# A change to a kernel

A Trainium2 kernel in raw Bass for eight cores. Each change is traced through the code before it is run; then its result is given, and at the end why.

## The inputs

From the reference program:

~~~python
D_MODEL = 1024
BATCH = 8
SEQ = 2048
DEPTH = 1
DEC_BATCH = 128
DEC_SEQ = 8
PAST_LEN = 16384
D_INNER = 2 * D_MODEL
HEAD_DIM = 64
N_HEADS = D_INNER // HEAD_DIM
N_GROUPS = 8
HEADS_PER_GROUP = N_HEADS // N_GROUPS
D_STATE = 128
CONV_W = 4
CONV_DIM = D_INNER + 2 * N_GROUPS * D_STATE
CHUNK = 128
POOL_DIM = D_MODEL
POOL_WINDOWS = (2, 4, 8, 16)
N_POOL_GROUPS = len(POOL_WINDOWS)
POOL_GC = POOL_DIM // N_POOL_GROUPS
POOL_BUF = max(POOL_WINDOWS) - 1
N_BRANCH = 2
IN_DIM = D_INNER + CONV_DIM + N_HEADS + POOL_DIM + N_BRANCH * D_MODEL
D_FF = 2816
PLE_DIM = 256
EPS = 1e-6
def setup_inputs(seed: int = 0) -> dict:
    key = jax.random.key(seed)
    ks = iter(jax.random.split(key, 48))
    f32 = jnp.float32
    nrm = lambda shape, s: jax.random.normal(next(ks), shape, f32) * s
    gain = lambda shape: 1.0 + nrm(shape, 0.02)
    d = {}
    d['x_prompt'] = nrm((BATCH, SEQ, D_MODEL), 1.0)
    d['x_sample'] = nrm((DEC_BATCH, DEC_SEQ, D_MODEL), 1.0)
    d['state_ssm'] = nrm((DEPTH, DEC_BATCH, N_HEADS, HEAD_DIM, D_STATE), 0.1)
    d['state_conv'] = nrm((DEPTH, DEC_BATCH, CONV_W - 1, CONV_DIM), 1.0)
    d['state_pool'] = nrm((DEPTH, DEC_BATCH, POOL_BUF, POOL_DIM), 1.0)
    d['p_prompt'] = nrm((DEPTH, BATCH, SEQ, PLE_DIM), 1.0)
    d['p_sample'] = nrm((DEPTH, DEC_BATCH, DEC_SEQ, PLE_DIM), 1.0)
    d['norm_ffn1'] = gain((DEPTH, D_MODEL))
    d['w_ffn1_gu'] = nrm((DEPTH, D_MODEL, 2 * D_FF), D_MODEL ** -0.5)
    d['w_ffn1_down'] = nrm((DEPTH, D_FF, D_MODEL), D_FF ** -0.5)
    d['norm_mix'] = gain((DEPTH, D_MODEL))
    d['w_in'] = nrm((DEPTH, D_MODEL, IN_DIM), D_MODEL ** -0.5)
    d['conv_w'] = nrm((DEPTH, CONV_W, CONV_DIM), CONV_W ** -0.5)
    d['conv_b'] = nrm((DEPTH, CONV_DIM), 0.01)
    dt0 = jnp.exp(jax.random.uniform(next(ks), (DEPTH, N_HEADS), f32,
                                     minval=math.log(1e-3), maxval=math.log(1e-1)))
    d['dt_bias'] = dt0 + jnp.log(-jnp.expm1(-dt0))
    d['a_log'] = jnp.log(jax.random.uniform(next(ks), (DEPTH, N_HEADS), f32, minval=1.0, maxval=16.0))
    d['d_skip'] = gain((DEPTH, N_HEADS))
    d['norm_ssd'] = gain((DEPTH, D_INNER))
    d['w_ssd_out'] = nrm((DEPTH, D_INNER, D_MODEL), D_INNER ** -0.5)
    d['w_pool_group'] = nrm((DEPTH, N_POOL_GROUPS, POOL_GC, POOL_GC), POOL_GC ** -0.5)
    d['pool_scale'] = gain((DEPTH, POOL_DIM))
    d['w_pool_out'] = nrm((DEPTH, POOL_DIM, D_MODEL), POOL_DIM ** -0.5)
    d['w_o'] = nrm((DEPTH, D_MODEL, D_MODEL), D_MODEL ** -0.5)
    d['norm_ffn2'] = gain((DEPTH, D_MODEL))
    d['w_ffn2_gu'] = nrm((DEPTH, D_MODEL, 2 * D_FF), D_MODEL ** -0.5)
    d['w_ffn2_down'] = nrm((DEPTH, D_FF, D_MODEL), D_FF ** -0.5)
    d['norm_ple'] = gain((DEPTH, D_MODEL))
    d['w_ple_gate'] = nrm((DEPTH, D_MODEL, D_MODEL), D_MODEL ** -0.5)
    d['w_ple'] = nrm((DEPTH, PLE_DIM, D_MODEL), PLE_DIM ** -0.5)
    d['norm_final'] = gain((D_MODEL,))
    return d
~~~

## The kernel

This version passes the check below. Parts that the changes do not touch are left out, as marked.

~~~python
import numpy as np
from contextlib import ExitStack
import concourse.bass as bass
import concourse.mybir as mybir
from concourse.bass_utils import run_bass_kernel_spmd
F32 = mybir.dt.float32
BF16 = mybir.dt.bfloat16
AF = mybir.ActivationFunctionType
ALU = mybir.AluOpType
NT = 1152
NTOK = 2176
EPS = 1e-6
# ... lines 13 to 15 left out
ALL = (0, 1, 2, 3, 4, 5, 6, 7)
# ... lines 17 to 20 left out
        self.lo, self.n, self.sample = lo, n, sample
# ... lines 22 to 26 left out
        self.first, self.last = s == 0, s == 1
        self.col0 = s * 1024
        self.nt = 1152 if s else 1024
        self.ts = [(lo, min(512, self.nt - lo)) for lo in range(0, self.nt, 512)]
# ... lines 31 to 36 left out
        self.sb, self.g, self.part = sb, g, part
        self.n, self.nch, self.lo, self.sample = part.n, part.nch, part.lo, part.sample
# ... lines 39 to 74 left out
def slot_plan():
    at, holder, turn = {}, {}, 0
# ... lines 77 to 96 left out
class Count:
# ... lines 98 to 101 left out
    def up(self, *events):
        self.n += self.step
        for e in events:
            self.new[e] = self.n
        return self.sem
    def at(self, event):
# ... lines 108 to 112 left out
    def wait_ge(self, count, event):
        v = count.at(event)
        if self.seen.get(count.sem.name, 0) < v:
            self.seen[count.sem.name] = v
            self.e.wait_ge(count.sem, v)
# ... lines 118 to 129 left out
    for gi, w in enumerate((2, 4, 8, 16)):
# ... lines 131 to 135 left out
class K:
    def __init__(self, nc, es, told):
# ... lines 138 to 142 left out
        def sb(name, shape, dt=F32):
            return es.enter_context(nc.sbuf_tensor("sb_" + name, list(shape), dt))
# ... lines 145 to 154 left out
        self.pool0 = din("pool0", [128, 8, 368])
        self.vec_d = din("vec", [128, 240]); self.s96_d = din("s96", [96, 2])
        self.cst = {k: din("c_" + k, list(v.shape)) for k, v in _consts().items()}
        self.o_ssm_p = dout("o_ssm_p", [128, 8, 256]); self.o_conv_p = dout("o_conv_p", [128, 96]); self.o_pool_p = dout("o_pool_p", [128, 120])
        self.o_ssm_s = dout("o_ssm_s", [128, 8, 16, 256]); self.o_conv_s = dout("o_conv_s", [128, 8, 4 * 176]); self.o_pool_s = dout("o_pool_s", [128, 8, 368])
        self.hscr = nc.dram_tensor("hscr", [128, 8, NT], F32).ap()
        self.ident_b = sb("ident_b", [128, 128], BF16); self.ident_f = sb("ident_f", [32, 32])
        self.one1024 = sb("one1024", [128, 128], BF16); self.one256 = sb("one256", [128, 128], BF16)
        self.farp = sb("farp", [128, 128]); self.fars = sb("fars", [128, 128])
        self.cms = sb("cms", [96, 128]); self.ic16 = sb("ic16", [128, 64]); self.rowsel = sb("rowsel", [128, 16])
        self.sel = sb("sel", [96, 32], BF16)
# ... lines 166 to 172 stand in the diff
        self.xn = sb("xn", [128, 8, NT], BF16)
        wsl = [sb("wsl%d" % i, [128, 8, 512], BF16) for i in range(4)]
        NA, NB, NR = 36864, 50688, 54272
        arena = es.enter_context(nc.sbuf_tensor("sb_arena", [128, (NA + NB + NR) // 2], BF16))
        def carve(off, shape, dt=F32):
            free = int(np.prod(shape)) * (2 if dt == BF16 else 4)
            assert off + free <= NA + NB + NR
            ap = arena[:, off // 2:(off + free) // 2]
            if dt != BF16:
                ap = ap.bitcast(dt)
            if len(shape) == 2:
                ap = ap.rearrange("p (a b) -> p a b", a=shape[0])
            elif len(shape) == 3:
                ap = ap.rearrange("p (a b c) -> p a b c", a=shape[0], b=shape[1])
            return ap
        A, B, R = 0, NA, NA + NB
        BT = B + 36864
# ... lines 190 to 197 left out
        self.y_all = carve(B, [16, NT], BF16)
# ... lines 199 to 204 left out
        self.pre16 = carve(R + 35328, [4, 516], BF16)
# ... lines 206 to 208 left out
        self.sq2s = carve(R + 53280, [2, 128], BF16)
        self.Sv = carve(A, [3, 256]); self.ST16 = carve(A + 3072, [4, 256], BF16); self.y2 = carve(A + 5120, [2, 512])
        self.S0 = [carve(A + 9216 + i * 4096, [4, 256]) for i in range(3)]; self.S16 = [carve(A + 21504 + i * 2048, [4, 256], BF16) for i in range(2)]
        self.Bm = [carve(A + 25600 + i * 1024, [4, 128], BF16) for i in range(2)]; self.pre_s = carve(A + 27648, [4, 176])
        self.sel2 = carve(A + 30464, [4, 64], BF16); self.epms = carve(A + 30976, [256])
        self.xcs = [carve(A + 32000 + i * 1024, [4, 128], BF16) for i in range(2)]; self.szs = [carve(A + 34048 + i * 1024, [2, 128]) for i in range(2)]
        self.xws = carve(A + 36096, [256], BF16); self.y2s = carve(BT + 12288, [2, 128]); self.B_tms = carve(BT + 13312, [1, 128], BF16)
        self.cv = self.lbs
        self.rx = carve(B, [512]); self.ax = carve(B + 2048, [512]); self.ex = carve(B + 4096, [512]); self.dt = carve(B + 6144, [512])
        self.dtA = carve(B + 8192, [512]); self.acs = carve(B + 10240, [512]); self.seg = carve(B + 12288, [512]); self.lnd = carve(B + 14336, [512])
# ... lines 219 to 225 stand in the diff
        self.bank = [es.enter_context(nc.psum_tensor("bank%d" % i, [128, 512], F32)) for i in range(8)]
        self.counts = {}
        def count(name, step=1):
            c = Count(es.enter_context(nc.semaphore(name)), None if told is None else told[name], step)
            self.counts[name] = c
            return c
        self.mm_done = count("mm_done"); self.act_done = count("act_done")
        self.dve_done = count("dve_done"); self.pool_done = count("pool_done")
# ... lines 234 to 242 left out
        self.pool0_in = [count("pool0_in%d" % i, 16) for i in range(2)]
        self.pool_out = count("pool_out", 16)
# ... lines 245 to 249 left out
    def take(self, pe, name, ring=ALL):
        turn = self.rings.get(ring, 0)
        own = ring[turn % len(ring)]
        self.rings[ring] = turn + 1
        if self.holder[own] is not None and self.told is not None:
            before = ('out', self.holder[own])
            pe.wait_ge(self.act_done if before in self.act_done.told else self.dve_done, before)
        self.holder[own] = name
        self.at_bank[name] = own
        return self.bank[own]
    def of(self, name):
        return self.bank[self.at_bank[name]]
def head_halves(t):
    return t[:, :, 0:4:3, :]
def pe_program(k, e):
    pe = Lane(e)
    mm_done, act_done, dve_done, pool_done = k.mm_done, k.act_done, k.dve_done, k.pool_done
    def mm(out, l, r, start=True, stop=True):
        return e.matmul(out, l, r, start=start, stop=stop)
    def slab(s, w, q=0):
        n = SLOT[s, w][0]
        if (s, w) in FIRST:
            pe.wait_ge(k.w_first[2 * q + FIRST.index((s, w))], 'in')
        else:
            pe.wait_ge(k.wld[n], (s, w))
        return k.wsl[n]
    def norm(sb, nm, t, ring=ALL):
# ... lines 277 to 313 left out
        lo, n, c = part.lo, part.n, (sb.s, part.c0)
# ... lines 315 to 337 left out
        s, g, u, n, lo = un.sb.s, un.g, un.u, un.n, un.lo
# ... lines 339 to 349 left out
    def conv(un):
# ... lines 351 to 389 left out
        u, n, lo, g = un.u, un.n, un.lo, un.g
# ... lines 391 to 395 left out
        u, n, lo = un.u, un.n, un.lo
# ... lines 397 to 401 left out
        u, lo, g = un.u, un.lo, un.g
# ... lines 403 to 420 left out
    def y_sum(un):
        u = un.u
        xc = k.xc[un.i % 2]
        for pr in range(2):
            p = k.take(pe, ('y', u, pr), k.narrow)
            for c in range(4):
                cs = slice(c * 128, (c + 1) * 128)
# ... lines 428 to 431 left out
        for pr in range(2):
            p = k.take(pe, ('yo', u, pr), k.narrow)
            pe.wait_ge(act_done, ('ST16', u))
            for c in range(4):
                cs = slice(c * 128, (c + 1) * 128)
                i = mm(p[:, cs], k.ST16[:, c, pr * 128:(pr + 1) * 128], xc[:, 3, cs])
            i.then_inc(mm_done.up(('yo', u, pr)), 1)
# ... lines 439 to 446 left out
    def y_state(un, q):
# ... lines 448 to 454 left out
        i.then_inc(mm_done.up(('yo', un.g, q), ('y', u)), 1)
        pe.wait_ge(pool_done, ('Bm', un.g, q))
        pe.wait_ge(dve_done, ('xw', u))
        for b in (0, 2):
            pd = k.take(pe, ('dS', u, q, b), k.narrow if q % 2 else k.dense)
            for bb in range(2):
                i = mm(pd[:, bb * 256:(bb + 1) * 256], k.Bm[q % 2][:, b + bb, :], k.xws[:, :])
            i.then_inc(mm_done.up(('dS', u, q, b)), 1)
    def group_norm(un):
        u, n = un.u, un.n
        sq = k.sq2s if un.sample else k.sq2
        p = k.take(pe, ('nsum', u), k.narrow)
        for j in range(2):
# ... lines 468 to 473 stand in the diff
        k.dense, k.narrow = (0, 1, 2), (3, 4, 5, 6) if sb.s else (3, 4, 5, 6, 7)
        pe.wait_ge(k.const_in, 'all')
# ... lines 476 to 478 left out
        for i in range(len(units) + 2 + sb.s):
# ... lines 480 to 508 left out
                dt_turn(sb, sb.parts[i])
            if i == 1 and sb.s:
# ... lines 511 to 516 stand in the diff
                group_norm(s3)
            if s1:
                y_state(s1, 0)
# ... lines 520 to 527 left out
            if s1:
                y_state(s1, 1)
            if s2:
# ... lines 531 to 546 stand in the diff
        for dc in range(2):
            for t, (lo, n) in enumerate(sb.ts):
                p = k.take(pe, ('pg', s, 2 * gi + dc, t))
                for cc in range(2):
                    pe.wait_ge(dve_done, ('pooled', s, 2 * gi + cc))
                    i = mm(p[:, 0:n], w[:, 2 * gi + cc, dc * 128:(dc + 1) * 128], k.pooled[:, cc, lo:lo + n], cc == 0, cc == 1)
                i.then_inc(mm_done.up(('pg', s, 2 * gi + dc, t), ('used', s, ('pg',))), 1)
    def merge_a(sb, q):
        s = sb.s
        for c in range(2):
            mi = 2 * q + c
            for t, (lo, n) in enumerate(sb.ts):
# ... lines 559 to 565 left out
                for j in range(16):
                    for un in sb.units[j // 2 * 2:j // 2 * 2 + 2]:
                        pe.wait_ge(dve_done, ('y_all', un.u, j % 2))
                        if un.smp:
                            pe.wait_ge(dve_done, ('y_all', un.smp.u, j % 2))
                    i = mm(p[:, 0:n], w[:, j % 8, j // 8 * 256 + c * 128:j // 8 * 256 + (c + 1) * 128], k.y_all[:, j, lo:lo + n], j == 0, j == 15)
                i.then_inc(mm_done.up(('a', s, mi, t), ('used', s, ('so', q))), 1)
# ... lines 573 to 586 left out
    def out_proj(sb):
        s = sb.s
        for ct in range(2):
            for t, (lo, n) in enumerate(sb.ts):
                for m in range(4):
                    p = k.take(pe, ('o', s, ct * 4 + m, t))
                    w = slab(s, ('o', ct))
                    for j in range(8):
                        pe.wait_ge(dve_done, ('merged', s, j, t))
                        i = mm(p[:, 0:n], w[:, j, m * 128:(m + 1) * 128], k.merged[:, j, lo:lo + n], j == 0, j == 7)
                    i.then_inc(mm_done.up(('o', s, ct * 4 + m, t), ('used', s, ('o', ct))), 1)
                    if ct == 1 and t and m == 1:
                        norm(sb, 'ffn2', t - 1)
    def ple(sb):
        s = sb.s
        nxt = SBS[s + 1] if s == 0 else None
        for t, (lo, n) in enumerate(sb.ts):
            for ct in range(2):
                for m in range(4):
# ... lines 606 to 608 left out
                    for j in range(8):
                        pe.wait_ge(dve_done, ('xn', s, 'ple', t, j))
                        i = mm(p[:, 0:n], w[:, j, m * 128:(m + 1) * 128], k.xnP[:, j, lo:lo + n], j == 0, j == 7)
                    i.then_inc(mm_done.up(('plg', s, mi, t), ('used', s, ('plg', ct))), 1)
# ... lines 613 to 617 left out
                    i.then_inc(mm_done.up(('ple', s, mi, t), ('used', s, ('ple',))), 1)
# ... lines 619 to 623 left out
                        norm(sb, 'final', t - 1)
    pe.wait_ge(dve_done, 'setup')
    norm(SBS[0], 'ffn1', 0)
# ... lines 627 to 633 stand in the diff
        for gi in (2, 1, 0):
            pool_g(sb, gi)
        for q in range(4):
# ... lines 637 to 641 left out
def act_program(k, e):
    act = Lane(e)
    mm_done, act_done, dve_done, pool_done = k.mm_done, k.act_done, k.dve_done, k.pool_done
    squares = []
    def norm(sb, nm, t, src, ready):
        s, (lo, n) = sb.s, sb.ts[t]
# ... lines 648 to 655 left out
        if len(squares) > 1:
            act.wait_ge(dve_done, ('xn',) + squares[-2][1:] + (7,))
        e.activation(k.rs[:, 0:n], k.of(name)[:, 0:n], AF.Ln, bias=k.eps[:]).then_inc(act_done.up(('ln', s, nm, t), ('out', name)), 1)
# ... lines 659 to 674 left out
    def dt_one(sb, part):
# ... lines 676 to 680 left out
        p = k.of(('dt', c))
        e.activation(k.ax[0:96, 0:n], p[0:96, 0:n], AF.Abs, bias=k.s96[:, 0:1]).then_inc(act_done.up(('ax', c)), 1)
        e.activation(k.rx[0:96, 0:n], p[0:96, 0:n], AF.Relu, bias=k.s96[:, 0:1]).then_inc(act_done.up(('rx', c), ('out', ('dt', c))), 1)
# ... lines 684 to 690 stand in the diff
        e.activation(k.lnd[0:96, 0:n], k.dt[0:96, 0:n], AF.Ln).then_inc(act_done.up(('lnd', c)), 1)
        act.wait_ge(dve_done, ('seg', c))
        e.activation(k.seg[0:96, 0:n], k.seg[0:96, 0:n], AF.Exp).then_inc(act_done.up(('ds', c)), 1)
# ... lines 694 to 701 left out
    def pre(un, js):
        u, n = un.u, un.n
        if un.sample:
            j = js[0]
            act.wait_ge(mm_done, ('proj', u, j + 1))
            act.wait_ge(k.cst0_in, ('cst0', un.g))
# ... lines 708 to 710 left out
        for j in js:
# ... lines 712 to 714 left out
            if last_tokens(un):
                e.copy(k.ctail[:, un.idx[j], :], p[:, 509:512]).then_inc(act_done.up(('ctail', un.g)), 1)
            e.copy(k.pre16[:, j, 3:3 + n], p[:, 0:n]).then_inc(act_done.up(('pre', u, j), ('out', ('proj', u, j))), 1)
    def to_tokens(un):
# ... lines 719 to 721 left out
        e.copy(head_halves(k.x_tm[:, :]), k.of(('x_tm', u))[:, :].bitcast(BF16)[:, 0:1024].rearrange("p (c e d) -> p c e d", c=8, e=2)).then_inc(
# ... lines 723 to 816 left out
    def silu_x(un):
        u, n = un.u, un.n
        b = un.sb.units[un.i - 2] if un.i >= 2 and not un.sample else None
        if un.sample:
            act.wait_ge(dve_done, ('cv', u))
            if un.g >= 2:
                act.wait_ge(dve_done, ('yd', (1, un.g - 2, 2)))
                act.wait_ge(mm_done, ('yo', un.g - 2, 3))
# ... lines 825 to 827 left out
        for j in range(4):
            act.wait_ge(mm_done, ('conv', u, j))
            if b:
                act.wait_ge(dve_done, ('yd', b.u, 1))
# ... lines 832 to 837 stand in the diff
            act.wait_ge(k.const_in, 'all')
            act.wait_ge(k.vec_in, 'vec')
            e.activation(k.A96[:], k.s96[:, 1:2], AF.Exp).then_inc(act_done.up('A96'), 1)
        dt_one(sb, sb.parts[0])
        for i in range(len(units) + 2 + sb.s):
# ... lines 843 to 861 left out
            if s1:
                decay_w(s1)
# ... lines 864 to 869 stand in the diff
                pre(un, (2, 3))
            if s0:
# ... lines 872 to 893 left out
            if s0:
                silu_x(s0)
# ... lines 896 to 926 stand in the diff
            m = 2 * gi + dc
            for t, (lo, n) in enumerate(sb.ts):
                act.wait_ge(mm_done, ('pg', s, m, t))
                e.activation(k.pooled2[:, m, lo:lo + n], k.of(('pg', s, m, t))[:, 0:n], AF.Copy, scale=k.vec[:, VC['pscale'] + m:VC['pscale'] + m + 1]).then_inc(
                    act_done.up(('pooled2', s, m, t), ('out', ('pg', s, m, t))), 1)
    tanhs = []
    def merge(sb):
        s = sb.s
        for mi in range(8):
            for t, (lo, n) in enumerate(sb.ts):
                for what, done in (('ga', 'gs'), ('gb', 't1')):
# ... lines 938 to 947 left out
        for t, (lo, n) in enumerate(sb.ts):
# ... lines 949 to 965 left out
    for t in range(2):
        norm(SBS[0], 'ffn1', t, k.h, lambda j: act.wait_ge(k.xld[t], ('x', 0, t)))
# ... lines 968 to 974 stand in the diff
        for gi in (2, 1, 0):
            pool_g(sb, gi)
# ... lines 977 to 983 left out
def last_unit(sb):
    return sb.units[-1].smp.u if sb.s else sb.units[-1].u
# ... lines 986 to 988 left out
def dve_program(k, e):
    dve = Lane(e)
    mm_done, act_done, dve_done, pool_done = k.mm_done, k.act_done, k.dve_done, k.pool_done
    def vcol(name, c):
        return k.vec[:, VC[name] + c:VC[name] + c + 1]
    def norm(sb, nm, t, src, dst):
        s, (lo, n) = sb.s, sb.ts[t]
        dve.wait_ge(act_done, ('rs', s, nm, t))
        for j in range(8):
            e.scalar_tensor_tensor(dst[:, j, lo:lo + n], src[:, j, lo:lo + n], vcol(nm, j), k.rs[:, 0:n], ALU.mult, ALU.mult).then_inc(dve_done.up(('xn', s, nm, t, j)), 1)
    def ffn(sb, f, after, dst):
        s = sb.s
        for jt in range(0, NF, 4):
            for t, (lo, n) in enumerate(sb.ts):
                for q in range(min(4, NF - jt)):
# ... lines 1004 to 1006 left out
                    e.tensor_tensor(k.hid[:, jt + q, lo:lo + n], k.of(('up',) + name)[:, 0:n], k.tmpA[turn_of(k, name) % 2][:, 0:n], ALU.mult).then_inc(
# ... lines 1008 to 1037 left out
        e.tensor_copy(k.hi[0:96, 0:n], k.acs[0:96, 0:n]).then_inc(dve_done.up(('hi', c)), 1)
# ... lines 1039 to 1072 left out
            e.tensor_tensor(k.yoe[:, j, 0:n], k.of(('yo', u, j))[:, 0:n], k.epm[:, j, 0:n], ALU.mult).then_inc(dve_done.up(('yoe', u, j), ('out', ('yo', u, j))), 1)
# ... lines 1074 to 1078 left out
            e.tensor_tensor(k.y2[:, j, 0:n], k.y2[:, j, 0:n], k.yoe[:, j, 0:n], ALU.add).then_inc(dve_done.up(('ye', u, j)), 1)
# ... lines 1080 to 1093 left out
        e.tensor_tensor(k.y2s[:, :, :], k.y2s[:, :, :], k.epms[:, :].rearrange("p (j t) -> p j t", j=2), ALU.add).then_inc(dve_done.up(('ye', u)), 1)
# ... lines 1095 to 1148 left out
    def states(un):
# ... lines 1150 to 1157 left out
        for c in range(4):
            src = k.S[:, g, :] if c == 0 else k.Sv[:, c - 1, :]
            dst = k.S[:, g, :] if c == 3 else k.Sv[:, c, :]
# ... lines 1161 to 1164 left out
            elif s:
                dve.wait_ge(dve_done, ('S', (0, g, 1), 3))
            if c == 3:
                dve.wait_ge(act_done, ('ST0', u))
            e.tensor_tensor(dst.rearrange("p (h d) -> p h d", h=4), src.rearrange("p (h d) -> p h d", h=4),
                            cd[:, 4 * g:4 * g + 4, un.part.c0 + c].unsqueeze(2).to_broadcast([128, 4, 64]), ALU.mult).then_inc(dve_done.up(('Sd', u, c)), 1)
            dve.wait_ge(mm_done, ('dS', u, c // 2 * 2))
            dve.wait_ge(dve_done, ('Sd', u, c))
            e.tensor_tensor(dst, dst, k.of(('dS', u, c // 2 * 2))[:, c % 2 * 256:(c % 2 + 1) * 256], ALU.add).then_inc(
                dve_done.up(('S', u, c), *([('out', ('dS', u, c - 1))] if c % 2 else [])), 1)
    def sample_states(un, q):
# ... lines 1176 to 1178 left out
        for b in (0, 2):
            dve.wait_ge(mm_done, ('dS', u, q, b))
            S = k.S0[kk % 3][:, b:b + 2, :]
            e.tensor_tensor(S, S, k.of(('dS', u, q, b))[:, :].rearrange("p (b d) -> p b d", b=2), ALU.add).then_inc(
                dve_done.up(('S0', g, q), ('out', ('dS', u, q, b))), 1)
    def conv(un):
# ... lines 1185 to 1191 left out
        for tap in range(4):
            for j in range(4):
                wcol = vcol('conv_w', g * 16 + tap * 4 + j)
                cv = k.cv[:, j, :].rearrange("p (b t) -> p b t", t=8)
                if tap == 0:
                    e.tensor_scalar(cv, pview(j, tap, tap + 8), wcol, vcol('conv_b', un.idx[j]), ALU.mult, ALU.add).then_inc(dve_done.up(('cvt', u, j, tap)), 1)
# ... lines 1198 to 1203 stand in the diff
            dve.wait_ge(k.const_in, 'all')
            dve.wait_ge(act_done, 'A96')
            e.tensor_scalar(k.A96[:], k.A96[:], -1.0, None, ALU.mult).then_inc(dve_done.up('A96'), 1)
            dve.wait_ge(dve_done, 'A96')
        dt_one(sb, sb.parts[0])
        norm(sb, 'mix', len(sb.ts) - 1, k.h, k.xn)
        for i in range(len(units) + 2 + sb.s):
# ... lines 1211 to 1239 left out
            if s1:
                sample_states(s1, 0)
            if s2:
# ... lines 1243 to 1248 stand in the diff
                group_norm(s3)
            if s1:
                sample_states(s1, 1)
# ... lines 1252 to 1298 stand in the diff
            for t, (lo, n) in enumerate(sb.ts):
                gs, t1 = k.gs[q % 2], k.t1[q % 2]
                dve.wait_ge(mm_done, ('a', s, mi, t))
# ... lines 1302 to 1304 left out
                e.scalar_tensor_tensor(gs[:, 0:n], k.tg[0][:, 0:n], 1.0, k.of(('a', s, mi, t))[:, 0:n], ALU.add, ALU.mult).then_inc(dve_done.up(('gs', s, mi, t), ('out', ('a', s, mi, t))), 1)
                dve.wait_ge(mm_done, ('b', s, mi, t))
                dve.wait_ge(act_done, ('tgb', s, mi, t))
                e.scalar_tensor_tensor(t1[:, 0:n], k.tg[1][:, 0:n], 1.0, k.of(('b', s, mi, t))[:, 0:n], ALU.add, ALU.mult).then_inc(dve_done.up(('t1', s, mi, t), ('out', ('b', s, mi, t))), 1)
                dve.wait_ge(dve_done, ('t1', s, mi, t))
                e.tensor_tensor(k.merged[:, mi, lo:lo + n], gs[:, 0:n], t1[:, 0:n], ALU.add).then_inc(dve_done.up(('merged', s, mi, t)), 1)
                merges.append(('merged', s, mi, t))
                q += 1
    def out_proj(sb):
        s = sb.s
        for ct in range(2):
            for t, (lo, n) in enumerate(sb.ts):
                dve.wait_ge(k.h_in[t], ('h', s, t))
                for m in range(4):
# ... lines 1319 to 1321 left out
                    e.scalar_tensor_tensor(hm, k.of(name)[:, 0:n], 0.5, hm, ALU.mult, ALU.add).then_inc(dve_done.up(('ho', s, ct * 4 + m, t), ('out', name)), 1)
# ... lines 1323 to 1325 left out
    def ple(sb):
        s, q = sb.s, 0
        nxt = SBS[1] if s == 0 else None
        for t, (lo, n) in enumerate(sb.ts):
            for ct in range(2):
                for m in range(4):
# ... lines 1332 to 1337 left out
                    e.scalar_tensor_tensor(k.tmpD[q % 2][:, 0:n], k.tmpA[q % 2][:, 0:n], 1.0, k.of(('ple',) + name)[:, 0:n], ALU.add, ALU.mult).then_inc(
# ... lines 1339 to 1341 left out
                    e.scalar_tensor_tensor(hm, k.tmpD[q % 2][:, 0:n], 0.5, hm, ALU.mult, ALU.add).then_inc(dve_done.up(('hp',) + name), 1)
# ... lines 1343 to 1353 left out
    e.memset(k.eps[:], EPS)
    e.memset(k.ones96[:], 1.0)
    e.memset(k.one[:], 1.0).then_inc(dve_done.up('setup'), 1)
    dve.wait_ge(k.vec_in, 'vec')
    for t in range(2):
        norm(SBS[0], 'ffn1', t, k.h, k.xn)
    for sb in SBS:
        if sb.s:
# ... lines 1362 to 1368 stand in the diff
        ffn(sb, 2, 'ple', k.xnP)
        ple(sb)
# ... lines 1371 to 1374 left out
    for sb in SBS:
# ... lines 1376 to 1380 left out
def pool_program(k, e):
    pool = Lane(e)
    mm_done, act_done, dve_done, pool_done = k.mm_done, k.act_done, k.dve_done, k.pool_done
    def load(s, w):
        n, before = SLOT[s, w]
        if before:
            pool.wait_ge(mm_done, ('used',) + before)
        if n >= 4 and w[0] in ('so', 'gab'):
            pool.wait_ge(mm_done, ('pg', s, 1, len(SBS[s].ts) - 1))
        for (t, r0, nk, c0, ncol, k0, at0) in PLAN[w]:
            e.dma_start(out=k.wsl[n][:, k0:k0 + nk, at0:at0 + ncol], in_=k.dram[t][r0:r0 + nk * 128, c0:c0 + ncol].rearrange("(kc p) n -> p kc n", p=128)).then_inc(
                k.wld[n].up((s, w)), 16)
    def diag(sb, g):
        b = (sb.s, g - 1, 1) if g else ((0, 7, 1) if sb.s else None)
        if b:
            pool.wait_ge(mm_done, ('conv', b, 3))
        col = VC['conv_w'] + g * 16
        e.tensor_tensor(k.DG[:, :, :], k.ident_b[:, :].unsqueeze(1).to_broadcast([128, 16, 128]), k.vec[:, col:col + 16].unsqueeze(2).to_broadcast([128, 16, 128]), ALU.mult).then_inc(
# ... lines 1399 to 1409 left out
                e.tensor_copy(k.tail16[:, g - 1, :, :], k.pre16[:, :, 512:515]).then_inc(pool_done.up(('tailsave', b)), 1)
# ... lines 1411 to 1441 left out
    def mask_b(un, q):
# ... lines 1443 to 1446 left out
        e.tensor_tensor(k.Bm[q % 2][:, :, :], k.B_tms[:, 0, :].unsqueeze(1).to_broadcast([128, 4, 128]), k.rowsel[:, 4 * q:4 * q + 4].unsqueeze(2).to_broadcast([128, 4, 128]), ALU.mult).then_inc(
            pool_done.up(('Bm', g, q)), 1)
    def sample_states(un, q):
# ... lines 1450 to 1453 left out
        S = k.S0[kk % 3][:, :, :].rearrange("p b (h d) -> p b h d", h=4)
        e.tensor_tensor(S, S, k.cds[:, 4 * g:4 * g + 4, 4 * q:4 * q + 4].rearrange("p h b -> p b h").unsqueeze(3).to_broadcast([128, 4, 4, 64]), ALU.mult).then_inc(
            pool_done.up(('S0d', g, q)), 1)
    def mixer(sb):
# ... lines 1458 to 1470 left out
        pool.wait_ge(dve_done, ('xn', s, 'mix', len(sb.ts) - 1, 7))
        pair_sel(sb, 0)
        for i in range(len(units) + 2 + s):
            un, u1, u2, s0, s1, s2, s3 = around(units, i)
            if un and i:
                tails(un)
            if s1:
                lbm(s1)
            if un and un.p == 0 and i:
                diag(sb, un.g)
            if u2:
# ... lines 1482 to 1495 left out
                sample_states(s2, 3)
            if un and un.p == 0 and un.g:
# ... lines 1498 to 1516 stand in the diff
            e.memset(vb[:, :, 0:15], 0.0).then_inc(pool_done.up(('vtail', s, gi)), 1)
        else:
            if gi < 2:
                pool.wait_ge(k.pool_out, ('pool', gi + 2))
            e.tensor_copy(vb[:, :, 0:15], k.ptail[:, 2 * gi:2 * gi + 2, :]).then_inc(pool_done.up(('vtail', s, gi)), 1)
    def pool_save(sb, gi):
        s, vb = sb.s, k.vb[gi % 2]
        for c in range(2):
            pool.wait_ge(act_done, ('v', s, 2 * gi + c, len(sb.ts) - 1))
        pool.wait_ge(pool_done, ('vtail', s, gi))
        e.tensor_copy(k.ptail[:, 2 * gi:2 * gi + 2, :], vb[:, :, 1024:1039]).then_inc(pool_done.up(('ptail', s, gi)), 1)
# ... lines 1528 to 1535 left out
    e.memset(k.S[:], 0.0).then_inc(pool_done.up('S zero'), 1)
    ffn_loads = lambda s, f: [load(s, w) for w in PLAN if w[0] in ('gate', 'up', 'down') and w[1] == f and (s, w) not in FIRST]
    pool.wait_ge(k.xld[1], ('x', 0, 1))
    for sb in SBS:
        s = sb.s
        ffn_loads(s, 1)
        if s == 0:
            pool.wait_ge(k.vec_in, 'vec')
# ... lines 1544 to 1553 stand in the diff
        pool_tails(sb, 0)
        pool_save(sb, 1)
        pool_save(sb, 0)
        for w in PLAN:
            if w[0] in ('so', 'gab', 'po', 'o') and w != ('so', 0):
                load(s, w)
# ... lines 1560 to 1564 left out
def sp_program(k, e):
    sp = Lane(e)
    mm_done, act_done, dve_done, pool_done = k.mm_done, k.act_done, k.dve_done, k.pool_done
    e.dma_start(out=k.vec[:], in_=k.vec_d).then_inc(k.vec_in.up('vec'), 16)
    for t, (lo, n) in enumerate(SBS[0].ts):
        if t:
            sp.wait_ge(k.xld[0], ('x', 0, 0))
# ... lines 1572 to 1577 left out
    def s0_load(kk):
        if kk >= 3:
            sp.wait_ge(k.s0_out[kk % 3], ('s0', kk - 3))
        e.dma_start(out=k.S0[kk % 3][:, :, :], in_=k.ssm0[:, kk // 4, kk % 4 * 4:kk % 4 * 4 + 4, :]).then_inc(k.s0_in[kk % 3].up(('s0', kk)), 16)
    def s0_store(kk):
        sp.wait_ge(dve_done, ('S0', kk // 4, kk % 4))
        e.dma_start(out=k.o_ssm_s[:, kk // 4, kk % 4 * 4:kk % 4 * 4 + 4, :], in_=k.S0[kk % 3][:, :, :]).then_inc(k.s0_out[kk % 3].up(('s0', kk)), 16)
    def conv_load(g):
        if g:
            sp.wait_ge(k.cst0_out, ('cst0', g - 1))
            sp.wait_ge(dve_done, ('cv', (1, g - 1, 2)))
        e.dma_start(out=k.pre_s[:, :, :], in_=k.conv0[:, g, :].rearrange("p (j t) -> p j t", j=4)).then_inc(k.cst0_in.up(('cst0', g)), 16)
    for sb in SBS:
        s = sb.s
        for t, (lo, n) in enumerate(sb.ts):
            for m in range(4, 8):
                sp.wait_ge(dve_done, ('hd', s, 1, m, t))
            e.dma_start(out=k.hscr[:, :, lo:lo + n], in_=k.h[:, :, lo:lo + n]).then_inc(k.h_out.up(('h', s)), 16)
        if s:
            sp.wait_ge(k.h_out, ('h', 1))
            sp.wait_ge(dve_done, ('xn', 1, 'mix', 2, 7))
            sp.wait_ge(act_done, ('sq', 1, 'mix', 2, 7))
# ... lines 1600 to 1602 left out
            for g in range(8):
                u = (1, g, 2)
                sp.wait_ge(act_done, ('pre', u, 2))
                e.dma_start(out=k.o_conv_s[:, g, :].rearrange("p (j t) -> p j t", j=4), in_=k.pre_s[:, :, :]).then_inc(k.cst0_out.up(('cst0', g)), 16)
# ... lines 1607 to 1612 left out
            sp.wait_ge(dve_done, ('S', (1, 7, 1), 3))
            e.dma_start(out=k.o_ssm_p, in_=k.S[:, :, :]).then_inc(k.tails_out.up('end'), 16)
            sp.wait_ge(act_done, ('ctail', 7))
            e.dma_start(out=k.o_conv_p, in_=k.ctail[:, :, :].rearrange("p a b -> p (a b)")).then_inc(k.tails_out.up('end'), 16)
            for gi in (3, 2, 1, 0):
                if gi < 2:
                    sp.wait_ge(k.pool_out, ('pool', gi + 2))
# ... lines 1620 to 1628 stand in the diff
                if gi in (2, 1, 0):
                    pool_store(k, sp, e, gi + 1)
            pool_store(k, sp, e, 0)
            sp.wait_ge(pool_done, ('ptail', 1, 0))
            e.dma_start(out=k.o_pool_p, in_=k.ptail[:, :, :].rearrange("p a b -> p (a b)")).then_inc(k.tails_out.up('end'), 16)
            sp.wait_ge(k.pool_out, ('pool', 0))
        sp.wait_ge(dve_done, ('pooled', s, 1))
        sp.wait_ge(pool_done, ('ptail', s, 0))
        for t, (lo, n) in enumerate(sb.ts):
            e.dma_start(out=k.h[:, :, lo:lo + n], in_=k.hscr[:, :, lo:lo + n]).then_inc(k.h_in[t].up(('h', s, t)), 16)
        if s == 0:
            for m in range(8):
                sp.wait_ge(mm_done, ('down', 0, 2, m, 1))
            for t, (lo, n) in enumerate(SBS[1].ts):
                e.dma_start(out=k.xst[:, :, lo:lo + n], in_=k.xT[:, :, 1024 + lo:1024 + lo + n]).then_inc(k.xst_in[t].up(('xst', t)), 16)
        for t, (lo, n) in enumerate(sb.ts):
            sp.wait_ge(dve_done, ('xn', s, 'final', t, 7))
            e.dma_start(out=k.yT[:, :, sb.col0 + lo:sb.col0 + lo + n], in_=k.h[:, :, lo:lo + n]).then_inc(k.y_out.up(('y', s)), 16)
        if s == 0:
            sp.wait_ge(k.y_out, ('y', 0))
            for t, (lo, n) in enumerate(SBS[1].ts):
                e.dma_start(out=k.h[:, :, lo:lo + n], in_=k.xT[:, :, 1024 + lo:1024 + lo + n]).then_inc(k.xld[t].up(('x', 1, t)), 16)
    sp.wait_ge(k.y_out, ('y', 1))
    sp.wait_ge(k.tails_out, 'end')
    sp.wait_ge(k.cst0_out, ('cst0', 7))
    for i in range(3):
        sp.wait_ge(k.s0_out[i], ('s0', [kk for kk in range(32) if kk % 3 == i][-1]))
def pool_store(k, sp, e, gi):
    for c in range(2):
        sp.wait_ge(k.act_done, ('v', 1, 2 * gi + c, 2))
    e.dma_start(out=k.o_pool_s[:, 2 * gi:2 * gi + 2, :], in_=k.vb[gi % 2][:, :, 1039:1407]).then_inc(k.pool_out.up(('pool', gi)), 16)
# ... lines 1660 to 1738 left out
~~~

## The check

Each version is built for the chip and then run in the instruction-level simulator with its race detector on. The run must end, and the outputs must be finite and agree with the reference within bounds. A version can fail by a data race, a semaphore race, a deadlock, NaN or inf, wrong values, a read of memory that it has not written, or a refusal by the build. The simulator fills memory that was never written with NaN and refuses most reads of bytes that still belong to an earlier tile. The race detector takes semaphore waits and drains, with what follows from them, as order. Queue order serves between TensorE's matmuls and transposes, except in the row-tile case below; on another engine it does not order a compute instruction's write after an earlier compute instruction's read, whatever the distance. It also counts as data races, when nothing orders them, two engines on one PSUM bank and 32-partition quadrant, reads included; two matmuls from different row tiles of one tiling mode into one bank and quadrant; and two Pool instructions in which different Q7 cores both read or both write the same 16 partitions, the cores being counted from each operand's start partition. A wait on an engine's compute instruction covers its earlier compute instructions. Most reads of SBUF or PSUM bytes last written under another tensor's name are refused, padding included.

## Change 1, to the kernel above

~~~diff
--- before.py
+++ after.py
@@ -166,7 +166,7 @@
         self.vec = sb("vec", [128, 240]); self.s96 = sb("s96", [96, 2]); self.A96 = sb("A96", [96, 1])
         self.ones96 = sb("ones96", [96, 128])
         self.wdt = sb("wdt", [128, 8, 96], BF16)
-        self.one = sb("one", [96, 1]); self.eps = sb("eps", [128, 1])
+        self.one = sb("one", [128, 1]); self.eps = sb("eps", [128, 1])
         self.S = sb("S", [128, 8, 256])
         self.x_tms = sb("x_tms", [128, 2, 4, 64], BF16); self.lbs = sb("lbs", [128, 4, 128])
         self.tail16 = sb("tail16", [128, 8, 4, 3], BF16); self.ctail = sb("ctail", [128, 32, 3]); self.ptail = sb("ptail", [128, 8, 15])
@@ -219,7 +219,8 @@
         self.lb = carve(B + 16384, [512]); self.dtds = carve(B + 18432, [512]); self.hi = carve(B + 20480, [512], BF16); self.mid = carve(B + 21504, [512], BF16)
         self.res = carve(B + 22528, [512]); self.res2 = carve(B + 24576, [512])
         VL = 1039 + 368
-        self.vb = [carve(A + i * 11264, [2, VL]) for i in range(2)]; self.pw = [carve(A + 22528, [2, VL]), carve(R, [2, VL])]
+        self.vb = [carve(A + 9216 + i * 11264, [2, VL]) for i in range(2)]; self.pw = [carve(R, [2, VL + 1]), carve(R + 35328, [2, VL + 1])]
+        self.t16 = carve(BT + 12288, [32])
         self.pooled = carve(R + 11264, [2, NT], BF16); self.pooled2 = carve(R + 16384, [8, NT], BF16); self.merged = carve(R + 35328, [8, NT], BF16)
         self.gs = [carve(BT + i * 2048, [512]) for i in range(2)]; self.t1 = [carve(BT + 4096 + i * 2048, [512]) for i in range(2)]
         self.tg = [carve(BT + 8192 + i * 2048, [512]) for i in range(2)]
@@ -468,6 +469,16 @@
             pe.wait_ge(act_done, ('sq2', u, j))
             i = mm(p[:, 0:n], k.one256[:], sq[:, j, 0:n], j == 0, j == 1)
         i.then_inc(mm_done.up(('nsum', u)), 1)
+    def pool_v(sb, gi, ring=ALL):
+        s = sb.s
+        for c in range(2):
+            m = 2 * gi + c
+            w = slab(s, ('v', m // 4))
+            for t, (lo, n) in enumerate(sb.ts):
+                p = k.take(pe, ('v', s, m, t), ring)
+                for j in range(8):
+                    i = mm(p[:, 0:n], w[:, j, m % 4 * 128:(m % 4 + 1) * 128], k.xn[:, j, lo:lo + n], j == 0, j == 7)
+                i.then_inc(mm_done.up(('v', s, m, t), ('used', s, ('v', m // 4))), 1)
     def mixer(sb):
         units = sb.units
         last_t = len(sb.ts) - 1
@@ -511,6 +522,8 @@
                 dt_sum(sb, sb.parts[2])
             if u1:
                 states(u1)
+            if i == 17 and sb.first:
+                pool_v(sb, 2, k.dense)
             if u2:
                 group_norm(u2)
             if s3:
@@ -531,16 +544,8 @@
                 y_state(s2, 3)
             if un:
                 conv(un)
-    def pool_v(sb, gi):
-        s = sb.s
-        for c in range(2):
-            m = 2 * gi + c
-            w = slab(s, ('v', m // 4))
-            for t, (lo, n) in enumerate(sb.ts):
-                p = k.take(pe, ('v', s, m, t))
-                for j in range(8):
-                    i = mm(p[:, 0:n], w[:, j, m % 4 * 128:(m % 4 + 1) * 128], k.xn[:, j, lo:lo + n], j == 0, j == 7)
-                i.then_inc(mm_done.up(('v', s, m, t), ('used', s, ('v', m // 4))), 1)
+            if i == 16 and sb.first:
+                pool_v(sb, 3, k.dense)
     def pool_g(sb, gi):
         s = sb.s
         w = slab(s, ('pg',))
@@ -627,7 +632,7 @@
     for sb in SBS:
         ffn(sb, 1, 'ffn1', (lambda: norm(sb, 'ffn1', 1)) if sb.first else (lambda: norm(SBS[0], 'final', 1)), 'mix')
         mixer(sb)
-        for gi in (3, 2, 1):
+        for gi in (1,) if sb.first else (3, 2, 1):
             pool_v(sb, gi)
         pool_g(sb, 3)
         pool_v(sb, 0)
@@ -684,7 +689,7 @@
         act.wait_ge(act_done, ('ax', c))
         e.activation(k.ex[0:96, 0:n], k.ax[0:96, 0:n], AF.Exp, scale=-1.0).then_inc(act_done.up(('ex', c)), 1)
         act.wait_ge(act_done, ('ex', c))
-        e.activation(k.ex[0:96, 0:n], k.ex[0:96, 0:n], AF.Ln, bias=k.one[:, :]).then_inc(act_done.up(('softplus', c)), 1)
+        e.activation(k.ex[0:96, 0:n], k.ex[0:96, 0:n], AF.Ln, bias=k.one[0:96, :]).then_inc(act_done.up(('softplus', c)), 1)
     def dt_two(sb, part):
         n, c = part.n, (sb.s, part.c0)
         act.wait_ge(dve_done, ('dt', c))
@@ -832,6 +837,28 @@
                 act.wait_ge(mm_done, ('yo', b.u, 1))
             e.activation(xc[:, j, 0:n], k.of(('conv', u, j))[:, 0:n], AF.Silu,
                          bias=k.vec[:, VC['conv_b'] + un.idx[j]:VC['conv_b'] + un.idx[j] + 1]).then_inc(act_done.up(('xc', u, j), ('out', ('conv', u, j))), 1)
+    def pool_v(sb, gi):
+        s = sb.s
+        for c in range(2):
+            m = 2 * gi + c
+            for t, (lo, n) in enumerate(sb.ts):
+                act.wait_ge(mm_done, ('v', s, m, t))
+                p = k.of(('v', s, m, t))
+                vb = k.vb[gi % 2]
+                act.wait_ge(pool_done, ('vtail', s, gi))
+                if gi < 2:
+                    act.wait_ge(dve_done, ('pooled', s, 2 * gi + 5))
+                    act.wait_ge(pool_done, ('ptail', s, gi + 2))
+                    if s:
+                        act.wait_ge(k.pool_out, ('pool', gi + 2))
+                if s:
+                    act.wait_ge(k.pool0_in[gi % 2], ('pool0', gi))
+                np_ = max(0, min(n, 1024 - lo))
+                if np_ > 0:
+                    i = e.copy(vb[:, c, 15 + lo:15 + lo + np_], p[:, 0:np_])
+                if np_ < n:
+                    i = e.copy(vb[:, c, 1039:1407].rearrange("p (b t) -> p b t", t=23)[:, :, 15:23], p[:, np_:n].rearrange("p (b t) -> p b t", t=8))
+                i.then_inc(act_done.up(('v', s, m, t), ('out', ('v', s, m, t))), 1)
     def mixer(sb):
         units = sb.units
         if sb.first:
@@ -864,6 +891,8 @@
                 s_cast(s1, 1)
             if s2:
                 s_cast(s2, 3)
+            if i == 17 and sb.first:
+                pool_v(sb, 2)
             if u2:
                 square(u2)
             if un:
@@ -896,31 +925,11 @@
                 s_cast(s0, 0)
             if s1:
                 s_cast(s1, 2)
+            if i == 16 and sb.first:
+                pool_v(sb, 3)
             if i == 0:
                 dt_one(sb, sb.parts[1])
                 dt_two(sb, sb.parts[1])
-    def pool_v(sb, gi):
-        s = sb.s
-        for c in range(2):
-            m = 2 * gi + c
-            for t, (lo, n) in enumerate(sb.ts):
-                act.wait_ge(mm_done, ('v', s, m, t))
-                p = k.of(('v', s, m, t))
-                vb = k.vb[gi % 2]
-                act.wait_ge(pool_done, ('vtail', s, gi))
-                if gi < 2:
-                    act.wait_ge(dve_done, ('pooled', s, 2 * gi + 5))
-                    act.wait_ge(pool_done, ('ptail', s, gi + 2))
-                    if s:
-                        act.wait_ge(k.pool_out, ('pool', gi + 2))
-                if s:
-                    act.wait_ge(k.pool0_in[gi % 2], ('pool0', gi))
-                np_ = max(0, min(n, 1024 - lo))
-                if np_ > 0:
-                    i = e.copy(vb[:, c, 15 + lo:15 + lo + np_], p[:, 0:np_])
-                if np_ < n:
-                    i = e.copy(vb[:, c, 1039:1407].rearrange("p (b t) -> p b t", t=23)[:, :, 15:23], p[:, np_:n].rearrange("p (b t) -> p b t", t=8))
-                i.then_inc(act_done.up(('v', s, m, t), ('out', ('v', s, m, t))), 1)
     def pool_g(sb, gi):
         s = sb.s
         for dc in range(2):
@@ -968,7 +977,7 @@
     for sb in SBS:
         ffn(sb, 1, 'mix')
         mixer(sb)
-        for gi in (3, 2, 1):
+        for gi in (1,) if sb.first else (3, 2, 1):
             pool_v(sb, gi)
         pool_g(sb, 3)
         pool_v(sb, 0)
@@ -1198,6 +1207,64 @@
                 else:
                     dve.wait_ge(dve_done, ('cvt', u, j, tap - 1))
                     e.scalar_tensor_tensor(cv, pview(j, tap, tap + 8), wcol, cv, ALU.mult, ALU.add).then_inc(dve_done.up(('cvt', u, j, tap), ('cv', u)), 1)
+    def views(sb, t, lo, hi):
+        v = [t[:, :, lo:15 + 1024 - hi]]
+        if sb.s:
+            v.append(t[:, :, 1039:1407].rearrange("p k (b t) -> p k b t", t=23)[:, :, :, lo:23 - hi])
+        return v
+    def pool_stage(sb, gi):
+        s, w = sb.s, (2, 4, 8, 16)[gi]
+        vb = k.vb[gi % 2]
+        if gi == 3:
+            dve.wait_ge(dve_done, ('ye', (s, 7, 1), 1))
+            dve.wait_ge(mm_done, ('yo', (s, 7, 1), 1))
+        else:
+            dve.wait_ge(dve_done, ('pooled', s, 2 * gi + 3))
+        for c in range(2):
+            for t in range(len(sb.ts)):
+                dve.wait_ge(act_done, ('v', s, 2 * gi + c, t))
+        dve.wait_ge(pool_done, ('vtail', s, gi))
+        if gi < 3:
+            dve.wait_ge(dve_done, ('pooled', s, 2 * gi + 3))
+            dve.wait_ge(mm_done, ('pg', s, 2 * gi + 3, len(sb.ts) - 1))
+        cur, sh, pi = vb, 1, 0
+        if w >= 8:
+            L = 1407 if s else 1039
+            e.memset(k.pw[0][:, :, 0:1], 0.0).then_inc(dve_done.up(('pw0', s, gi)), 1)
+            for c in range(2):
+                e.tensor_tensor_scan(k.pw[0][:, c, 1:1 + L], k.one[:, :].to_broadcast([128, L]), vb[:, c, 0:L], 0.0, ALU.mult, ALU.add).then_inc(dve_done.up(('cs', s, gi)), 1)
+            dve.wait_ge(dve_done, ('pw0', s, gi))
+            dve.wait_ge(dve_done, ('cs', s, gi))
+            e.tensor_tensor(k.pw[1][:, :, 15:1039], k.pw[0][:, :, 16:1040], k.pw[0][:, :, 16 - w:1040 - w], ALU.subtract).then_inc(dve_done.up(('pw', s, gi, w)), 1)
+            for c in range(2 if s else 0):
+                o, a, b = [t[:, c, at:at + 368].rearrange("p (b t) -> p b t", t=23)[:, :, 15:23] for t, at in ((k.pw[1], 1039), (k.pw[0], 1040), (k.pw[0], 1040 - w))]
+                e.tensor_tensor(o, a, b, ALU.subtract).then_inc(dve_done.up(('pw', s, gi, w)), 1)
+            cur, sh = k.pw[1], w
+        while sh < w:
+            dst = k.pw[pi % 2]
+            if sh > 1:
+                dve.wait_ge(dve_done, ('pw', s, gi, sh))
+            for o, a, b in zip(views(sb, dst, 2 * sh - 1, 0), views(sb, cur, 2 * sh - 1, 0), views(sb, cur, sh - 1, sh)):
+                if len(o.shape) == 4:
+                    for c in range(2):
+                        e.tensor_tensor(o[:, c], a[:, c], b[:, c], ALU.add).then_inc(dve_done.up(('pw', s, gi, 2 * sh)), 1)
+                else:
+                    e.tensor_tensor(o, a, b, ALU.add).then_inc(dve_done.up(('pw', s, gi, 2 * sh)), 1)
+            cur = dst
+            pi += 1
+            sh *= 2
+        dve.wait_ge(dve_done, ('pw', s, gi, w))
+        for c in range(2):
+            m = 2 * gi + c
+            for q, (a, v) in enumerate(zip(views(sb, cur, 15, 0), views(sb, vb, 15, 0))):
+                out = k.pooled[:, c, 1024:1152].rearrange("p (b t) -> p b t", t=8) if q else k.pooled[:, c, 0:1024]
+                e.scalar_tensor_tensor(out, a[:, c], 1.0 / w, v[:, c], ALU.mult, ALU.subtract).then_inc(dve_done.up(('pooled0' if sb.first else 'pooled', s, m)), 1)
+            if sb.first:
+                t16 = k.t16
+                dve.wait_ge(dve_done, ('pooled0', s, m))
+                e.tensor_tensor(t16[:, c * 16:c * 16 + 16], cur[:, c, 15:31], k.ic16[:, gi * 16:(gi + 1) * 16], ALU.mult).then_inc(dve_done.up(('t16', gi, c)), 1)
+                dve.wait_ge(dve_done, ('t16', gi, c))
+                e.tensor_tensor(k.pooled[:, c, 0:16], t16[:, c * 16:c * 16 + 16], vb[:, c, 15:31], ALU.subtract).then_inc(dve_done.up(('pooled', s, m)), 1)
     def mixer(sb):
         units = sb.units
         if sb.first:
@@ -1243,6 +1310,8 @@
                 sample_states(s2, 2)
             if s0:
                 conv(s0)
+            if i == 17 and sb.first:
+                pool_stage(sb, 3)
             if u2:
                 group_norm(u2)
             if s3:
@@ -1252,47 +1321,6 @@
             if s2:
                 sample_states(s2, 3)
                 y_out_s(s2)
-    def views(sb, t, lo, hi):
-        v = [t[:, :, lo:15 + 1024 - hi]]
-        if sb.s:
-            v.append(t[:, :, 1039:1407].rearrange("p k (b t) -> p k b t", t=23)[:, :, :, lo:23 - hi])
-        return v
-    def pool_stage(sb, gi):
-        s, w = sb.s, (2, 4, 8, 16)[gi]
-        vb = k.vb[gi % 2]
-        for c in range(2):
-            for t in range(len(sb.ts)):
-                dve.wait_ge(act_done, ('v', s, 2 * gi + c, t))
-        dve.wait_ge(pool_done, ('vtail', s, gi))
-        if gi < 3:
-            dve.wait_ge(dve_done, ('pooled', s, 2 * gi + 3))
-            dve.wait_ge(mm_done, ('pg', s, 2 * gi + 3, len(sb.ts) - 1))
-        cur, sh, pi = vb, 1, 0
-        while sh < w:
-            dst = k.pw[pi % 2]
-            if sh > 1:
-                dve.wait_ge(dve_done, ('pw', s, gi, sh))
-            for o, a, b in zip(views(sb, dst, 2 * sh - 1, 0), views(sb, cur, 2 * sh - 1, 0), views(sb, cur, sh - 1, sh)):
-                if len(o.shape) == 4:
-                    for c in range(2):
-                        e.tensor_tensor(o[:, c], a[:, c], b[:, c], ALU.add).then_inc(dve_done.up(('pw', s, gi, 2 * sh)), 1)
-                else:
-                    e.tensor_tensor(o, a, b, ALU.add).then_inc(dve_done.up(('pw', s, gi, 2 * sh)), 1)
-            cur = dst
-            pi += 1
-            sh *= 2
-        dve.wait_ge(dve_done, ('pw', s, gi, w))
-        for c in range(2):
-            m = 2 * gi + c
-            for q, (a, v) in enumerate(zip(views(sb, cur, 15, 0), views(sb, vb, 15, 0))):
-                out = k.pooled[:, c, 1024:1152].rearrange("p (b t) -> p b t", t=8) if q else k.pooled[:, c, 0:1024]
-                e.scalar_tensor_tensor(out, a[:, c], 1.0 / w, v[:, c], ALU.mult, ALU.subtract).then_inc(dve_done.up(('pooled0' if sb.first else 'pooled', s, m)), 1)
-            if sb.first:
-                t16 = k.gs[0]
-                dve.wait_ge(dve_done, ('pooled0', s, m))
-                e.tensor_tensor(t16[:, c * 16:c * 16 + 16], cur[:, c, 15:31], k.ic16[:, gi * 16:(gi + 1) * 16], ALU.mult).then_inc(dve_done.up(('t16', gi, c)), 1)
-                dve.wait_ge(dve_done, ('t16', gi, c))
-                e.tensor_tensor(k.pooled[:, c, 0:16], t16[:, c * 16:c * 16 + 16], vb[:, c, 15:31], ALU.subtract).then_inc(dve_done.up(('pooled', s, m)), 1)
     def merge(sb):
         s, q = sb.s, 0
         for mi in range(8):
@@ -1362,7 +1390,7 @@
             norm(SBS[0], 'final', 1, k.h, k.h)
         ffn(sb, 1, 'mix', k.xn)
         mixer(sb)
-        for gi in (3, 2, 1, 0):
+        for gi in (2, 1, 0) if sb.first else (3, 2, 1, 0):
             pool_stage(sb, gi)
         merge(sb)
         out_proj(sb)
@@ -1498,19 +1526,24 @@
                 pair_sel(sb, un.g)
             if un and un.p == 0 and un.g >= 1 and un.g < 7:
                 load(s, ('xz', un.g + 1)); load(s, ('bc', un.g + 1))
+            if i == 14:
+                load(s, ('v', 1)); load(s, ('v', 0))
+            if i == 16:
+                load(s, ('pg',)); load(s, ('so', 0))
+            if i == 15 and s == 0:
+                pool_tails(sb, 3)
+                pool_tails(sb, 2)
         if s == 0:
             pool.wait_ge(mm_done, ('conv', (0, 7, 1), 3))
             e.tensor_copy(k.tail16[:, 7, :, :], k.pre16[:, :, 512:515]).then_inc(pool_done.up(('tailsave', (0, 7, 1))), 1)
     def pool_tails(sb, gi):
         s, vb = sb.s, k.vb[gi % 2]
-        if gi >= 2:
+        if gi >= 2 and s:
             pool.wait_ge(dve_done, ('y_all', last_unit(sb), 1))
-            pool.wait_ge(dve_done, ('S', (s, 7, 1), 3))
-            pool.wait_ge(act_done, ('ST16', (s, 7, 1)))
-            pool.wait_ge(mm_done, ('yo', (s, 7, 1), 1))
-            for i in range(3 if s else 0):
+            pool.wait_ge(k.cst0_out, ('cst0', 7))
+            for i in range(3):
                 pool.wait_ge(k.s0_out[i], ('s0', [kk for kk in range(32) if kk % 3 == i][-1]))
-        else:
+        elif gi < 2:
             pool.wait_ge(dve_done, ('pooled', s, 2 * gi + 5))
             pool.wait_ge(pool_done, ('ptail', s, gi + 2))
         if s == 0:
@@ -1544,10 +1577,9 @@
             pool.wait_ge(k.const_in, 'all')
             pool.wait_ge(k.constb_in, 'all')
         mixer(sb)
-        load(s, ('v', 1)); load(s, ('v', 0))
-        pool_tails(sb, 3)
-        pool_tails(sb, 2)
-        load(s, ('pg',)); load(s, ('so', 0))
+        if s:
+            pool_tails(sb, 3)
+            pool_tails(sb, 2)
         pool_save(sb, 3)
         pool_tails(sb, 1)
         pool_save(sb, 2)
@@ -1620,9 +1652,7 @@
                     sp.wait_ge(dve_done, ('pooled', s, 2 * gi + 5))
                 else:
                     sp.wait_ge(dve_done, ('y_all', last_unit(sb), 1))
-                    sp.wait_ge(dve_done, ('S', (s, 7, 1), 3))
-                    sp.wait_ge(act_done, ('ST16', (s, 7, 1)))
-                    sp.wait_ge(mm_done, ('yo', (s, 7, 1), 1))
+                    sp.wait_ge(k.cst0_out, ('cst0', 7))
                     for i in range(3):
                         sp.wait_ge(k.s0_out[i], ('s0', [kk for kk in range(32) if kk % 3 == i][-1]))
                 e.dma_start(out=k.vb[gi % 2][:, :, 1039:1407], in_=k.pool0[:, 2 * gi:2 * gi + 2, :]).then_inc(k.pool0_in[gi % 2].up(('pool0', gi)), 16)
~~~

### Trace

1. The diff, in order.
   - `one` grows from [96, 1] to [128, 1].
   - `vb` moves to A+9216 and A+20480. `pw[0]` moves to R and `pw[1]` to R+35328, each [2, 1408]. `t16` gets BT+12288.
   - PE: `pool_v` takes a ring argument. In sb 0, `pool_v(3)` goes to i == 16 and `pool_v(2)` to i == 17, on `k.dense`. The tail loop keeps gi 1 there.
   - ACT: the same moves, and `dt_one` uses `k.one[0:96, :]`.
   - DVE: `pool_stage` gains waits and a scan for w >= 8, and stage 3 of sb 0 runs inside i == 17.
   - Pool: `v`, `pg` and `so 0` loads move into the loop. Tails 3 and 2 run at i == 15 in sb 0. Waits change in `pool_tails`.
   - SP: the waits before the `pool0` load change.

2. `one`. `e.memset(k.one[:], 1.0)` covers all 128 rows and raises 'setup'. The ACT bias is sliced to 96 rows, matching `ex[0:96]`. The scan reads it as a broadcast on DVE, which set it at the program's start with many waits in between. The growth is not in bytes per partition. Closed.

3. Arena sizes. `[2, 1408]` fp32 is 11264 bytes. `pw[0]` is R to R+11264, ending where `pooled` starts. `pw[1]` is R+35328 to R+46592, inside R's 54272. `t16` ends at BT+12416, and BT has 13824. `vb[0]` is A+9216 to A+20472 and `vb[1]` A+20480 to A+31736. All fit.

4. Does `vb` in sb 0 hit live mixer data? `Sv`, `ST16` and `y2` end at A+9216, so `vb[0]` starts after them. `S0`, `S16`, `Bm`, `pre_s`, `xcs` belong to sample units, which exist only in sb 1. `sel2` is at A+30464. In sb 0 the `vb[1]` columns used stop at 1039 of the second row: A+20480+5628+4156 = A+30264. That is below `sel2`. Closed for the printed names.

5. The scan. `pw[0]` column 0 is 0 and column n holds the sum of vb[0:n]. For output column x, `pw[0][x+1] - pw[0][x+1-w]` is the window of w ending at x: x = 15 reads 16 and 16-w, and x = 1038 reads 1039 and 1039-w. The sample rows use the same offsets, 1039 against 1040 and 1040-w. With L = 1407 the scan reads `vb` columns 0:15 (vtail), the prompt, and the sample columns (pool0 and copies), all written. In sb 0, L = 1039. For w = 2 and w = 4 the old loop still runs. fp32 throughout, and two inputs in SBUF from partition 0. The arithmetic closes.

6. PE and ACT pairing. PE issues `pool_v(3)` at the end of i = 16 and `pool_v(2)` in i = 17; ACT copies at the same turns. Are the weights there? `load(s, ('v', 1))` is at i == 14, and `slab` waits on `wld`. v 1 serves m 4 to 7, thus gi 2 and 3. The rest of the order, gi 1, then pg 3, then gi 0, is unchanged. `take` waits for the holder's 'out' event. The slot plan is left out, so the `before` of these loads cannot be checked.

7. Pool in i = 15 of sb 0 clears `vb[1]`, then `vb[0]`, columns 0:15, raising ('vtail', 0, 3) and ('vtail', 0, 2). ACT waits on those before copying. Pool had already waited on the 'mix' norm, which follows FFN 1, so FFN data in A is finished if its readers feed `h`. Fine so far.

8. The new place of `pw[1]`. `self.pre16 = carve(R + 35328, [4, 516], BF16)` has the same start: R+35328 to R+39456. Before the change `pw` lay at A+22528 and R, so no `pool_stage` scratch touched `pre16`. Stage 3 now writes `pw[1]` inside the mixer. Who still reads `pre16` at that time?

9. sb 0 has 16 units (8 groups, 2 parts), so the loop runs i = 0 to 17, and unit (0, 7, 1) is i = 15. PE's conv reads `pre16` there; those matmuls feed `xc`, then `yo`, and DVE waits on ('yo', (0, 7, 1), 1), which PE issues later. That reader closes.

10. Another reader stands in the Pool program after its loop: `pool.wait_ge(mm_done, ('conv', (0, 7, 1), 3))`, then `e.tensor_copy(k.tail16[:, 7, :, :], k.pre16[:, :, 512:515])`. It raises ('tailsave', (0, 7, 1)). It reads bytes 1024 to 1030 of each 1032-byte row: offsets 1024, 2056, 3088 and 4120 from R+35328.

11. DVE at i = 17 writes `k.pw[1][:, :, 15:1039]`: for c = 0 that is offset 60 to 4156. All four six-byte runs of step 10 lie inside. These are the same bytes on two engines, one reading and one writing.

12. Does any wait order the copy before the subtract? For gi == 3 DVE waits on ('ye', (0, 7, 1), 1), ('yo', (0, 7, 1), 1), the ACT 'v' copies, and ('vtail', 0, 3). The last is a Pool event, but from i = 15. A wait covers earlier Pool instructions only, and the tail copy comes after i = 15, 16 and 17. ('pw0'), ('cs') are DVE's own.

13. Could an indirect chain close it? The ACT 'v' copies wait on `mm_done` and on the same 'vtail'. PE's v matmuls for gi 3 wait on weights loaded at i = 14 and on banks released by ACT or DVE. The tail copy is the last instruction of Pool's mixer, so any earlier Pool event leaves it unordered. Nor does Pool wait for DVE's subtract first and then read safely: that order would read pooled sums as conv history. No printed line orders the pair either way.

14. What would the copy give if it lost? `tail16[:, 7]` would hold halves of fp32 window sums, and group 7 of sb 1 would start from wrong history. That is a consequence; the detector reports the unordered pair itself.

15. sb 1. Stage 3 runs after the mixer, and the tail copy is under `if s == 0`. `pool_tails` and SP drop the 'S', 'ST16' and 'yo' waits and gain ('cst0', 7), which protects `pre_s` under `vb[1]`; the state stores protect `S0`. `Sv`, `ST16` and `y2` no longer overlap `vb`. The other sample buffers there end their life before `y_all` of the last unit, as far as the printed lines go.

16. Forecast: values, sizes and operands hold, while the last tail copy of `pre16` on Pool and the first use of `pw[1]` on DVE share bytes with no wait between them. That is unordered on every schedule and is met in sb 0, before any output comparison. A data race is expected.

Verdict before the run: it fails with a data race (chance of passing: 7 in 100).

### Result

The version failed with a data race.

~~~text
RaceCondition: Single-core race (core 0)
WRITE(sb_arena) without proper synchronization with prior op READ(sb_arena) which is Pool instruction #210, but this WRITE is only synchronized with Pool instructions through #204.
Prior Instruction I-23360 :  PL TensorCopy out=[dt.bfloat16@sb_tail16_set+84:[[96, 128], [1, 12]]] in=[dt.bfloat16@sb_arena_set+61952:[[70912, 128], [516, 4], [1, 3]]]  update:S[pool_done]++1
Current Instruction I-19954 : DVE TensorTensor out=[dt.float32@sb_arena_set+30735:[[35456, 128], [1408, 2], [1, 1024]]] in=[dt.float32@sb_arena_set+21904:[[35456, 128], [1408, 2], [1, 1024]], dt.float32@sb_arena_set+21888:[[35456, 128], [1408, 2], [1, 1024]]] op=AluOpType.subtract  update:S[dve_done]++1
~~~

## Why change 1 failed

Another version passed the same check. Against the failing version:

~~~diff
--- before.py
+++ after.py
@@ -221,7 +221,7 @@
         VL = 1039 + 368
         self.vb = [carve(A + 9216 + i * 11264, [2, VL]) for i in range(2)]; self.pw = [carve(R, [2, VL + 1]), carve(R + 35328, [2, VL + 1])]
         self.t16 = carve(BT + 12288, [32])
-        self.pooled = carve(R + 11264, [2, NT], BF16); self.pooled2 = carve(R + 16384, [8, NT], BF16); self.merged = carve(R + 35328, [8, NT], BF16)
+        self.pooled = carve(R + 46592, [2, NT], BF16); self.pooled2 = carve(R + 16384, [8, NT], BF16); self.merged = carve(R + 35328, [8, NT], BF16)
         self.gs = [carve(BT + i * 2048, [512]) for i in range(2)]; self.t1 = [carve(BT + 4096 + i * 2048, [512]) for i in range(2)]
         self.tg = [carve(BT + 8192 + i * 2048, [512]) for i in range(2)]
         self.bank = [es.enter_context(nc.psum_tensor("bank%d" % i, [128, 512], F32)) for i in range(8)]
@@ -932,6 +932,8 @@
                 dt_two(sb, sb.parts[1])
     def pool_g(sb, gi):
         s = sb.s
+        if gi == 3:
+            act.wait_ge(dve_done, ('y_all', last_unit(sb), 1))
         for dc in range(2):
             m = 2 * gi + dc
             for t, (lo, n) in enumerate(sb.ts):
@@ -1218,6 +1220,8 @@
         if gi == 3:
             dve.wait_ge(dve_done, ('ye', (s, 7, 1), 1))
             dve.wait_ge(mm_done, ('yo', (s, 7, 1), 1))
+            if sb.first:
+                dve.wait_ge(pool_done, ('tailsave', (0, 7, 1)))
         else:
             dve.wait_ge(dve_done, ('pooled', s, 2 * gi + 3))
         for c in range(2):
@@ -1502,6 +1506,9 @@
             un, u1, u2, s0, s1, s2, s3 = around(units, i)
             if un and i:
                 tails(un)
+            if i == 16 and s == 0:
+                pool.wait_ge(mm_done, ('conv', (0, 7, 1), 3))
+                e.tensor_copy(k.tail16[:, 7, :, :], k.pre16[:, :, 512:515]).then_inc(pool_done.up(('tailsave', (0, 7, 1))), 1)
             if s1:
                 lbm(s1)
             if un and un.p == 0 and i:
@@ -1533,9 +1540,6 @@
             if i == 15 and s == 0:
                 pool_tails(sb, 3)
                 pool_tails(sb, 2)
-        if s == 0:
-            pool.wait_ge(mm_done, ('conv', (0, 7, 1), 3))
-            e.tensor_copy(k.tail16[:, 7, :, :], k.pre16[:, :, 512:515]).then_inc(pool_done.up(('tailsave', (0, 7, 1))), 1)
     def pool_tails(sb, gi):
         s, vb = sb.s, k.vb[gi % 2]
         if gi >= 2 and s:
~~~

The fault is a Pool read and a DVE write of the same arena bytes with no wait between them. The change carves `pw[1]` at `R + 35328`, the start of `pre16`, and runs `pool_stage(sb, 3)` at i == 17. R is 87552 bytes, so `pre16` starts at BF16 element 61440. The message's read at 61952 is column 512, and its output offset 84 is group 7 of `tail16`. The DVE write at fp32 element 30735 starts 60 bytes into the same place: the subtract into `pw[1]`, column 15.

The stage's only Pool wait, ('vtail', 0, 3), comes from i == 15, while the copy stands after Pool's loop: #210, with DVE synchronised only through #204. In the kernel before the change `pw` lay elsewhere, and `pool_tails` followed the copy, so 'vtail' covered it.

The repair adds `dve.wait_ge(pool_done, ('tailsave', (0, 7, 1)))`, a real order and so a cure, and moves the copy to i == 16. Whether the wait alone would end was not run.

The deciding rule comes from the message and from the Trainium skill, "Trainium Architecture — The Big Picture": engines run independently, and unsynchronised access to the same memory is a real hazard. A chip could therefore save window sums as conv history; not run.

The trace in hindsight. Steps 8 to 13 decided it: same start, the late `tail16` copy, and 'vtail' from i = 15. Recounted: the four runs at 1024, 2056, 3088 and 4120 lie in 60 to 4156; `vb[1]` stops at A+30264; BT has 13824 bytes. The result settles step 12's doubt: nothing ordered the pair.

Step 13's claim on 'ye' and 'yo', step 7's on FFN data and step 15's on other sample buffers rested on left-out lines. Step 16's "values, sizes and operands hold" is untested by this run, which stopped at the race; the passing version keeps the same scan, `one` and `vb`. The trace did not question `pooled` at R+11264, written before the last `group_norm`; the passing version moves it and adds an ACT wait on 'y_all', likely for another overlap with left-out buffers.

To carry over. When a stage moves earlier and its scratch moves onto another buffer, list every remaining reader of those bytes on other engines, and check that the event waited on is raised after that reader in its queue.
